# A change to a kernel

A Trainium2 kernel in Tile. Each change is traced through the code before it is run; then its result is given, and at the end why.

## The inputs

From the reference program:

~~~python
D_MODEL = 1024
BATCH = 1
SEQ = 512
DEPTH = 2
GRID_W = 64
CTX_LEN = 256
MIX_W = D_MODEL
N_MIXERS = 4
GROUP_W = MIX_W // N_MIXERS
HEAD_DIM = 64
A_HEADS = GROUP_W // HEAD_DIM
A_KV_HEADS = A_HEADS // 2
A_WINDOW = 128
A_BLOCK = 128
B_CHUNK = 128
B_GROUPS = 4
B_GROUP_W = GROUP_W // B_GROUPS
C_POOLS = (2, 4, 8, 16)
C_GROUP_W = GROUP_W // len(C_POOLS)
D_HEADS = GROUP_W // HEAD_DIM
D_WIN_ROWS = 8
D_WIN_COLS = 16
FF_DIM = ((8 * D_MODEL + 3 * 256 - 1) // (3 * 256)) * 256
ROPE_BASE = 10000.0
NORM_EPS = 1e-6
NEG_INF = -1e30
IN_WIDTHS = (A_HEADS * HEAD_DIM, A_KV_HEADS * HEAD_DIM, A_KV_HEADS * HEAD_DIM,
             GROUP_W, GROUP_W,
             GROUP_W,
             D_HEADS * HEAD_DIM, D_HEADS * HEAD_DIM, D_HEADS * HEAD_DIM)
IN_TOTAL = sum(IN_WIDTHS)
kernel_name = "hymba_style_hybrid_dit_block"
_drawn_inputs = setup_inputs
def setup_inputs(seed: int = 0) -> dict:
    key = jax.random.key(seed)
    ks = jax.random.split(key, 24)
    f32 = jnp.float32
    def nrm(k, shape, s):
        return jax.random.normal(k, shape, f32) * s
    D, L = D_MODEL, DEPTH
    return {
        "x": nrm(ks[0], (BATCH, SEQ, D), 1.0),
        "c": nrm(ks[1], (BATCH, D), 1.0),
        "ctx": nrm(ks[2], (BATCH, CTX_LEN, D), 1.0),
        "c_ctx": nrm(ks[3], (D,), 1.0),
        "w_mod": nrm(ks[4], (L, D, 6 * D), 0.5 * D ** -0.5),
        "b_mod": nrm(ks[5], (L, 6 * D), 0.02),
        "g_mix": 1.0 + nrm(ks[6], (L, D), 0.05),
        "g_ffn": 1.0 + nrm(ks[7], (L, D), 0.05),
        "w_in": nrm(ks[8], (L, D, IN_TOTAL), D ** -0.5),
        "w_out": nrm(ks[9], (L, MIX_W, D), MIX_W ** -0.5),
        "a_q_gain": 1.0 + nrm(ks[10], (L, HEAD_DIM), 0.05),
        "a_k_gain": 1.0 + nrm(ks[11], (L, HEAD_DIM), 0.05),
        "a_sink": nrm(ks[12], (L, A_HEADS), 0.5),
        "b_v_gain": 1.0 + nrm(ks[13], (L, GROUP_W), 0.05),
        "b_w_s": nrm(ks[14], (L, B_GROUPS, B_CHUNK, B_CHUNK), B_CHUNK ** -0.5),
        "b_b_s": 1.0 + nrm(ks[15], (L, B_GROUPS, B_CHUNK), 0.02),
        "c_w_pool": nrm(ks[16], (L, len(C_POOLS), C_GROUP_W, C_GROUP_W), C_GROUP_W ** -0.5),
        "c_scale": 1.0 + nrm(ks[17], (L, GROUP_W), 0.1),
        "d_q_gain": 1.0 + nrm(ks[18], (L, HEAD_DIM), 0.05),
        "d_k_gain": 1.0 + nrm(ks[19], (L, HEAD_DIM), 0.05),
        "d_rpb": nrm(ks[20], (L, D_HEADS, 2 * D_WIN_ROWS - 1, 2 * D_WIN_COLS - 1), 0.1),
        "w_gate": nrm(ks[21], (L, D, FF_DIM), D ** -0.5),
        "w_up": nrm(ks[22], (L, D, FF_DIM), D ** -0.5),
        "w_down": nrm(ks[23], (L, FF_DIM, D), FF_DIM ** -0.5),
    }
def setup_inputs(seed=0):
    import zlib
    import numpy as np
    out = dict(_drawn_inputs(seed))
    spreads = {}
    factors = {'ctx': 2.943,
     'g_mix': 3.296,
     'g_ffn': 2.693,
     'a_q_gain': 8.0,
     'a_k_gain': 8.0,
     'a_sink': 8.0,
     'b_v_gain': 7.296,
     'b_b_s': 8.0,
     'c_scale': 3.061,
     'd_q_gain': 8.0,
     'd_k_gain': 8.0,
     'd_rpb': 39.765}
    for name, (base, spread) in spreads.items():
        noise = np.random.default_rng([zlib.crc32(name.encode()), seed]).standard_normal(out[name].shape)
        drawn = base * np.exp(spread * noise) if base else spread * noise
        out[name] = __import__('jax').numpy.asarray(drawn.astype(out[name].dtype))
    for name, factor in factors.items():
        out[name] = (out[name] * factor).astype(out[name].dtype)
    return out
~~~

## The kernel

This version passes the check below. Parts that the changes do not touch are left out, as marked.

~~~python
from contextlib import ExitStack
import numpy as np
import concourse.bass as bass
from concourse import mybir
from concourse._compat import with_exitstack
F32 = mybir.dt.float32
F32R = mybir.dt.float32r
I32 = mybir.dt.int32
AF = mybir.ActivationFunctionType
OP = mybir.AluOpType
AX = mybir.AxisListType
PSUM = bass.MemoryType.PSUM
D = 1024
KT = 8
SEQ = 512
CTX = 256
NT = SEQ + CTX
# ... lines 18 to 29 stand in the diff
@with_exitstack
def hybrid_block(ctx: ExitStack, tc, t, out):
    nc = tc.nc
    V, S, G, T = nc.vector, nc.scalar, nc.gpsimd, nc.tensor
    const = ctx.enter_context(tc.tile_pool(name="const", bufs=1))
    sb = ctx.enter_context(tc.tile_pool(name="sb", bufs=1))
    small = ctx.enter_context(tc.tile_pool(name="small", bufs=4))
    psp = ctx.enter_context(tc.tile_pool(name="psp", bufs=1, space=PSUM))
    dramp = ctx.enter_context(tc.tile_pool(name="dramp", bufs=1, space=bass.MemoryType.DRAM))
    def tile(tag, shape, dtype=F32):
        return sb.tile(shape, dtype, tag=tag, name=tag, bufs=BUFS[tag])
    def psum(tag):
        return psp.tile([128, 512], F32, tag=tag, name=tag, bufs=BANKS[tag])
    ring = [tag for tag, n in BANKS.items() for _ in range(n)]
    turn = [0]
    def psum_any():
        turn[0] += 1
        return psum(ring[(turn[0] - 1) % len(ring)])
    def mm3(ps, ah, al, bh, bl, start, stop):
        T.matmul(ps, ah, bh, start=start, stop=False)
        T.matmul(ps, ah, bl, start=False, stop=False)
        T.matmul(ps, al, bh, start=False, stop=stop)
    def load_raw(src, tag):
        n = src.free_size()
        raw = tile(tag, [128, 1024])
        nc.sync.dma_start(raw[:, :n], src)
        return raw[:, :n]
    def wsplit(src):
        raw = load_raw(src, "raw")
        n = raw.free_size()
        w = tile("w", [128, 2, 1024], F32R)
        S.activation(w[:, 0, :n], raw, AF.Copy)
        V.tensor_sub(w[:, 1, :n], raw, w[:, 0, :n].bitcast(F32))
        return w
    def split_to(hi, lo, src):
        S.activation(hi, src, AF.Copy)
        V.tensor_sub(lo, src, hi.bitcast(F32))
    def rsqrt(src, n, scale, eps):
        x = small.tile([128, 8], F32, tag="rx", name="rx")[:, :n]
        y = small.tile([128, 8], F32, tag="ry", name="ry")[:, :n]
        z = small.tile([128, 8], F32, tag="rz", name="rz")[:, :n]
        V.tensor_scalar(x, src, scale, eps, op0=OP.mult, op1=OP.add)
        V.tensor_scalar(y.bitcast(I32), x.bitcast(I32), 1, None, op0=OP.logical_shift_right)
        V.tensor_scalar(y.bitcast(I32), y.bitcast(I32), -1.0, MAGIC, op0=OP.mult, op1=OP.add)
        for _ in range(3):
            V.tensor_mul(z, y, y)
            V.scalar_tensor_tensor(z, z, -0.5, x, op0=OP.mult, op1=OP.mult)
            V.scalar_tensor_tensor(y, z, 1.5, y, op0=OP.add, op1=OP.mult)
        return y
    def const_tile(name, shape, src=None, dtype=F32):
        x = const.tile(shape, dtype, name=name)
        if src is not None:
            nc.sync.dma_start(x, src)
# ... lines 83 to 129 stand in the diff
        def __init__(self, segs):
            self.n = segs[-1][1]
            self.acc = tile("row", [128, NT])
            self.first = True
        def add(self, x):
            n = self.n
            if self.first:
                S.activation(self.acc[:, :n], x[:, :n], AF.Square)
                self.first = False
                return
            sq = tile("row", [128, NT])
            S.activation(sq[:, :n], x[:, :n], AF.Square)
# ... lines 142 to 165 stand in the diff
    def attend_out(P, chunks, view):
        o = psum("po")
        n = len(chunks)
        for d0 in range(0, n, 4):
            part = chunks[d0:d0 + 4]
            pts = []
            for hh in range(2):
                pt = psum("pt")
                ptc = tile("pts", [128, 512])
                for i, (c0, lo, hi, vs) in enumerate(part):
                    T.transpose(pt[lo:hi, 128 * i:128 * i + 128] if lo == 0 else pt[:, 128 * i:128 * i + 128],
                                P[hh][:, c0:c0 + (hi if lo == 0 else 128)], ident)
                runs = []
                for i, (c0, lo, hi, vs) in enumerate(part):
# ... lines 180 to 183 left out
                for i0, i1, lo, hi in runs:
                    dst, src = ptc[lo:hi, 128 * i0:128 * i1], pt[lo:hi, 128 * i0:128 * i1]
# ... lines 186 to 190 left out
            for i, (c0, lo, hi, vs) in enumerate(part):
                for hh in range(2):
                    T.matmul(o[64 * hh:64 * hh + 64, :128], vs[hh][lo:hi], pts[hh][lo:hi, 128 * i:128 * i + 128],
                             start=d0 + i == 0, stop=d0 + i == n - 1)
        src = o[:, :128]
        if len(view.shape) == 3:
            src = src.rearrange("p (r c) -> p r c", c=16)
        S.activation(view, src, AF.Copy)
    def soft(Tt, n, m, out_cols):
        s = small.tile([128, 1], F32, tag="sum", name="sum")
        S.activation(Tt[:, :n], Tt[:, :n], AF.Exp, bias=m, scale=-1.0, accum_out=s)
        r = small.tile([128, 1], F32, tag="rs", name="rs")
        V.reciprocal(r, s)
        V.tensor_scalar(Tt[:, :out_cols], Tt[:, :out_cols], r, None, op0=OP.mult)
        return Tt[:, :out_cols]
# ... lines 206 to 226 stand in the diff
        last = l == DEPTH - 1
# ... lines 228 to 238 stand in the diff
        V.tensor_scalar(nsink, nsink, -1.0, None, op0=OP.mult)
        bvg = bc_tile("b_v_gain", 256)
        bs = const_tile("bs", [128, 4], t["bs"][l])
        csc = const_tile("csc", [128, 2], t["csc"][l])
        wpool = tile("post", [128, 2, 128])
        V.memset(wpool, 0.0)
        for j in range(2):
# ... lines 246 to 258 stand in the diff
                split_to(q4[:, :, 0], q4[:, :, 1], n_[:, 0:nq])
            if nk:
                kh4 = qk[:, nq:nq + nk].rearrange("p h (z d) -> p h z d", d=64)
                kl4 = qk[:, nq + nk:nq + 2 * nk].rearrange("p h (z d) -> p h z d", d=64)
                kb = n_[:, nq:nq + nk].unsqueeze(2).to_broadcast([128, nk, 2, 64])
                S.activation(kh4, kb, AF.Copy)
                V.tensor_sub(kl4, kb, kh4.bitcast(F32))
        grid = "p (r b c) -> p b r c"
        def post_qk(ps, b, nq, nk, gain, ng, rope, Q, K, window):
# ... lines 268 to 270 left out
            s2 = tile("post", [128, 2, nh, 64])
# ... lines 272 to 275 left out
            n_ = tile("post", [128, 2, nh, 64])
# ... lines 277 to 281 left out
                rot = tile("post", [128, 2, nh, 64])
# ... lines 283 to 291 left out
            qk = tile("st", [128, 2, nq + 2 * nk, 128], F32R)
            for i in range(2):
                split_qk(qk[:, i], n_[:, i], nq, nk)
            t0 = 128 * b
            def transposes(j0, gridded):
                pt = psum("tq")
                for h_ in range(2):
                    for i in range(2):
                        dst = pt[:, 256 * h_ + 128 * i:256 * h_ + 128 * i + 128]
                        if gridded:
                            dst = pt[:, 256 * h_:256 * h_ + 256]
                            dst = dst.rearrange("p (w i r c) -> p i r w c", w=4, i=2, r=2)[:, i]
                        T.transpose(dst, qk[:, i, j0 + h_].bitcast(F32), ident)
                return pt
            for j in range(nq // 2):
                w = window and b < 4
                pt = transposes(2 * j, w)
                if w:
                    S.activation(Q[j][:, :, :SEQ].rearrange("p h (w y x) -> p h w y x", w=4, y=2)[:, :, :, b // 2],
                                 pt.rearrange("p (h w x) -> p h w x", h=2, w=4), AF.Copy)
                else:
                    S.activation(Q[j][:, :, t0:t0 + 256], pt.rearrange("p (h x) -> p h x", h=2), AF.Copy)
# ... lines 314 to 324 stand in the diff
            for i in range(2):
                for k in range(KT):
                    u = w[k // 4].rearrange("p z (a c) -> p z a c", a=4)[:, :, k % 4, c0:c1]
                    mm3(ps[:, 256 * i:256 * i + n], lhs_nat(k, 0, b + i), lhs_nat(k, 1, b + i),
                        u[:, 0], u[:, 1], k == 0, k == KT - 1)
            return ps
        def group_units(name, g):
            return [wsplit(t[name][l, g, i]) for i in range(2)]
        tiles = (4, 0, 2)
        def d_proj(p):
            w = group_units("win_d", p)
            K = [tile("st", [128, 2, NT], F32R) for _ in range(2)]
            Q = tile("st", [128, 2, NT], F32R)
            for b in tiles:
# ... lines 339 to 375 stand in the diff
            for j in range(4):
                P = []
                for hh in range(2):
                    q = Q[:, hh, 128 * j:128 * j + 128]
                    kh, kl = K[0][:, hh], K[1][:, hh]
                    ps = psum("sc")
                    scores(ps[:, 0:256], q, kh[:, SEQ:NT], kl[:, SEQ:NT])
                    b0, b1, o0 = ((0, 3, 256), (1, 5, 0), (3, 7, 0), (5, 8, 448))[j]
                    nl = 64 * (b1 - b0)
                    scores(ps[:, 256:256 + nl], q, kh[:, :SEQ].rearrange(grid, r=8, c=8)[:, b0:b1],
                           kl[:, :SEQ].rearrange(grid, r=8, c=8)[:, b0:b1])
                    Tt = tile("T", [128, 648])
                    m1 = small.tile([128, 2], F32, tag="m1", name="m1")
                    V.tensor_tensor_reduce(Tt[:, 256:256 + nl], ps[:, 256:256 + nl], bias[hh][:, o0:o0 + nl],
                                           scale=1.0, scalar=3e38, op0=OP.add, op1=OP.min, accum_out=m1[:, 0:1])
# ... lines 391 to 411 left out
            Tt = tile("T", [128, 648])
# ... lines 413 to 429 left out
        def a_proj():
            K = [tile("st", [128, 2, NT], F32R) for _ in range(2)]
            VA = tile("row", [128, 6, 128])
# ... lines 433 to 437 left out
            Q = [tile("st", [128, 2, NT], F32R) for _ in range(2)]
# ... lines 439 to 445 left out
        def a_pair(n, p, Q, K, VA):
            P = []
            for hh in range(2):
                hd = 2 * hh + p
# ... lines 450 to 452 left out
                Tt = tile("T", [128, 648])
# ... lines 454 to 478 left out
        def b_proj():
            bu, bv = tile("st", [128, 6, 256]), tile("st", [128, 6, 256])
            mv = small.tile([128, 6, 2], F32, tag="mv", name="mv", bufs=1)
            for g, y in ((1, bv), (0, bu)):
                w = group_units("win_b", g)
                for b in tiles:
# ... lines 485 to 487 left out
                    b1 = tile("post", [128, 512])
# ... lines 489 to 494 left out
                    if g:
                        for i in (b, b + 1):
                            st = small.tile([128, 6], F32, tag="st", name="st")
# ... lines 498 to 504 left out
        def b_fin(bu, bv):
            ws = tile("post", [128, 512])
            nc.sync.dma_start(ws, t["ws"][l])
            for i0, i1 in toks:
                for g in range(4):
                    pz = psum("pj")
                    w = 64 * (i1 - i0)
                    T.matmul(pz[:, :w], ws[:, 128 * g:128 * g + 128], bv[:, i0:i1, 64 * g:64 * g + 64],
                             start=True, stop=True)
                    V.scalar_tensor_tensor(bu[:, i0:i1, 64 * g:64 * g + 64],
                                           pz[:, :w].rearrange("p (i c) -> p i c", c=64), bs[:, g:g + 1],
                                           bu[:, i0:i1, 64 * g:64 * g + 64], op0=OP.add, op1=OP.mult)
            for c in range(2):
                mix[2 + c] = tile("x", [128, NT])
                for i0, i1 in toks:
                    pt = psum("tq")
                    for i in range(i0, i1):
# ... lines 522 to 538 stand in the diff
                G.tensor_add(res[:, 1:W], y[:, 0:W - 1], y[:, 1:W])
                G.tensor_add(sA[64:128, 2:W - 1], res[64:128, 1:W - 2], res[64:128, 3:W])
            else:
                G.tensor_add(sA[:, 1:W], y[:, 0:W - 1], y[:, 1:W])
                G.tensor_add(sB[:, 2:W - 1], sA[:, 1:W - 2], sA[:, 3:W])
                G.tensor_add(res[:, 4:W - 3], sB[:, 2:W - 5], sB[:, 6:W - 1])
                G.tensor_add(sA[64:128, 8:W - 7], res[64:128, 4:W - 11], res[64:128, 12:W - 3])
            ph = tile("st", [128, 2, NT], F32R)
            for s0, s1, v in segs:
                n = s1 - s0
                o = pos[v]
                for q0, q1, src in ((0, 64, res), (64, 128, sA)):
                    for e, o1 in ((0, o), (1, o + n - 8)):
                        V.tensor_mul(src[q0:q1, o1:o1 + 8], src[q0:q1, o1:o1 + 8], edge[q0:q1, c, e])
                    V.scalar_tensor_tensor(sB[q0:q1, o:o + n], src[q0:q1, o:o + n], edge[q0:q1, c, 2, 0:1],
                                           y[q0:q1, o:o + n], op0=OP.mult, op1=OP.subtract)
                split_to(ph[:, 0, s0:s1], ph[:, 1, s0:s1], sB[:, o:o + n])
            return ph
        def c_fin(c, ph):
            mix[4 + c] = tile("x", [128, NT])
            for s0, s1, v in segs:
                n = s1 - s0
                ps = psum("pj")
                mm3(ps[:, :n], wph[:, 0, 128 * c:128 * c + 128], wph[:, 1, 128 * c:128 * c + 128],
                    ph[:, 0, s0:s1], ph[:, 1, s0:s1], True, True)
                S.activation(mix[4 + c][:, s0:s1], ps[:, :n], AF.Copy, scale=csc[:, c:c + 1])
        def d_group(p, Q, K, Vt):
            mix[6 + p] = tile("x", [128, NT])
            d_pair(p, Q, K, Vt)
            if not last:
                for i in (4, 5):
                    ctx_pair(i, Q, K[0], K[1],
                             [[Vt[:, x, 64 * hh:64 * hh + 64] for hh in range(2)] for x in (4, 5)], None, mix[6 + p])
        def a_group(p, Q, K, VA):
            mix[p] = tile("x", [128, NT])
            for n in range(4):
                a_pair(n, p, Q, K, VA)
            if not last:
                for i in (4, 5):
# ... lines 578 to 600 stand in the diff
            mh[k] = tile("h", [128, 2, NT], F32R)
            split_to(mh[k][:, 0, :ntok], mh[k][:, 1, :ntok], mix[k][:, :ntok])
        for k in range(KT):
            xs.append(load_x(t["xt"][:, k] if l == 0 else xdram[:, k]))
        def proj_out(w, nk, src, ks):
            outs = [psum_any() for _ in segs]
            for n, i in enumerate(ks):
                for (s0, s1, v), ps in zip(segs, outs):
                    mm3(ps[:, :s1 - s0], wf(w, i, 0), wf(w, i, 1), src[i][:, 0, s0:s1], src[i][:, 1, s0:s1],
                        n == 0, n == nk - 1)
            return outs
        def residual(x, outs, gate):
            for (s0, s1, v), ps in zip(segs, outs):
# ... lines 614 to 646 stand in the diff
                sq = Squares(segs)
            for mt in range(KT):
                n = b1 - b0
                w = wsplit(t["wd"][l, mt][:, b0:b1].rearrange("p k c -> p (k c)"))
                outs = proj_out(w, n, hid, range(n))
                x = xs[mt]
                residual(x, outs, per_feature(m, 5, mt))
                if final and last:
                    nc.sync.dma_start(out[:, mt], x[:, :SEQ])
# ... lines 656 to 663 stand in the diff
    c["ident"] = np.eye(128, dtype=f)
    half = 16
    inv = np.power(f(10000.0), -np.arange(half, dtype=f) / f(half)).astype(f)
    tok = np.arange(SEQ)
    pos = np.stack([tok // 64, tok % 64], 1).astype(f)
    ang = (pos[:, :, None] * inv[None, None, :]).astype(f)
    cos, sin = np.cos(ang).astype(f), np.sin(ang).astype(f)
    cosf = np.stack([cos, cos], 2).reshape(SEQ, 64)
    sinf = np.stack([-sin, sin], 2).reshape(SEQ, 64)
    c["cos"] = np.ascontiguousarray(cosf.reshape(4, 128, 64).transpose(1, 0, 2))
    c["sin"] = np.ascontiguousarray(sinf.reshape(4, 128, 64).transpose(1, 0, 2))
    q, k = np.arange(128)[:, None], np.arange(128)[None, :]
    am = np.zeros((128, 640), f)
    am[:, :128] = np.where(k >= q, 0, BIG)
    am[:, 512:] = np.where(k <= q, 0, BIG)
    c["amask"] = am
    def dm(j, b0, b1):
        cq = 16 * j + np.arange(16)
# ... lines 682 to 688 stand in the diff
        tt = np.arange(SEQ)
        cnt = np.clip(tt - w // 2 + w, 0, SEQ) - np.clip(tt - w // 2, 0, SEQ)
        r = f(w) / cnt.astype(f)
        e[i, 0], e[i, 1], e[i, 2] = r[:8], r[-8:], f(1) / f(w)
    c["edge"] = np.ascontiguousarray(np.repeat(e.reshape(2, 2, 3, 8), 64, axis=1).transpose(1, 0, 2, 3))
    return c
def _layouts(i):
    ac = np.ascontiguousarray
    L = DEPTH
    o = {}
    xt = np.concatenate([i["x"][0].T, i["ctx"][0].T], 1)
    o["xt"] = ac(xt.reshape(KT, 128, NT).transpose(1, 0, 2))
    o["cc"] = ac(np.stack([i["c"][0], i["c_ctx"]], 1).reshape(KT, 128, 2).transpose(1, 0, 2))
    cols = []
    for u in range(2):
        cols += [np.arange(512) + 512 * u, np.arange(512) + 1024 + 512 * u]
    cols += [np.arange(2048, 6144)]
# ... lines 706 to 711 stand in the diff
    w = i["w_in"].reshape(L, KT, 128, 2048)
    def tokmajor(c0):
        x = w[..., c0:c0 + 512].reshape(L, 2, 4, 128, 2, 256).transpose(0, 4, 1, 3, 2, 5)
        return ac(x.reshape(L, 2, 2, 128, 1024))
    swap = np.concatenate([np.arange(64) + 64 * h for h in (0, 2, 1, 3)])
    w = np.concatenate([w[..., swap], w[..., 256:]], -1)
    o["win_a"] = tokmajor(0)
    o["win_b"] = tokmajor(512)
    x = w[..., 1280:1792].reshape(L, 2, 4, 128, 2, 2, 128).transpose(0, 5, 1, 3, 2, 4, 6)
    o["win_d"] = ac(x.reshape(L, 2, 2, 128, 1024))
    def featmajor(x, k):
        n = x.shape[2] // 128
        x = x.reshape(L, k, 128, n, 128).transpose(0, 3, 2, 1, 4)
# ... lines 725 to 735 left out
    o["bs"] = ac(i["b_b_s"].transpose(0, 2, 1))
    o["wpool"] = ac(i["c_w_pool"].reshape(L, 2, 2, 64, 64).transpose(0, 2, 3, 1, 4))
    o["csc"] = ac(i["c_scale"].reshape(L, 2, 128).transpose(0, 2, 1))
    p = np.pad(i["d_rpb"], ((0, 0), (0, 0), (0, 0), (8, 9)))
    r, cq, kr, x = np.ogrid[:8, :16, :8, :32]
    o["rpb"] = ac(p[:, :, kr - r + 7, x - 8 - cq + 15 + 8].reshape(L, 4, 128, 8, 32))
    return o
def kernel(**inputs):
    import concourse.bacc as bacc
    import concourse.tile as tile
    from concourse.bass_utils import run_bass_kernel_spmd
    arrays = {**_layouts({k: np.asarray(v) for k, v in inputs.items()}), **_constants()}
    nc = bacc.Bacc("TRN2", target_bir_lowering=False, num_devices=1)
# ... lines 749 to 755 stand in the diff
    return np.ascontiguousarray(y.transpose(1, 0, 2).reshape(D, SEQ).T)[None]
~~~

## The check

Each version is built for the chip and then run in the instruction-level simulator with its race detector on. The run must end, and the outputs must be finite and agree with the reference within bounds. A version can fail by a data race, a semaphore race, a deadlock, NaN or inf, wrong values, a read of memory that it has not written, or a refusal by the build. The simulator fills memory that was never written with NaN and refuses most reads of bytes that still belong to an earlier tile. Tile gives a tile its slot at its first write; tiles of one tag take their slots in the order in which the code first writes them, while other ready work may be reordered; a deadlock over slots is found when the kernel is built.

## Change 1, to the kernel above

~~~diff
--- before.py
+++ after.py
@@ -18,12 +18,12 @@
 DEPTH = 2
 FFT = 22
 BLOCKS = ((0, 8), (8, 15), (15, 22))
-ORDER = (6, 7, 4, 0, 5, 1, 2, 3)
+ORDER = (4, 6, 7, 5, 0, 2, 3, 1)
 EPS = 1e-6
 BIG = 1e30
 W = 24 + NT
 BUFS = {"h": 8, "x": 8, "st": 8, "w": 3, "raw": 2, "mraw": 2, "T": 3, "pts": 2, "bias": 2, "row": 3, "post": 2,
-        "br": 1}
+        "br": 1, "rows": 1}
 BANKS = {"pj": 2, "sc": 2, "tq": 1, "pt": 1, "po": 1, "md": 1}
 MAGIC = float(0x5F3759DF)
 GELU_C = 0.7978845608028654
@@ -83,47 +83,99 @@
         return x
     cc = const_tile("cc", [128, KT, 2], t["cc"])
     ident = const_tile("ident", [128, 128], t["ident"])
-    ones = const_tile("ones", [128, 1])
+    ones = const_tile("ones", [128, 32])
     V.memset(ones, 1.0)
     cact = const_tile("cact", [128, KT, 32])
     V.memset(cact, 0.0)
     S.activation(cact[:, :, 0:2], cc, AF.Silu)
     def bcast(src, n):
         return bass.AP(tensor=src.tensor, offset=src.offset, ap=[[0, 128], [1, n]])
-    def mod_unit(u, mods):
-        m, bm, l = mods["m"], mods["bm"], mods["l"]
+    def mod_out(mods, pt, groups):
+        m, bm = mods["m"], mods["bm"]
+        for u, n, v, cols in groups:
+            for i, c in enumerate(cols):
+                b = bm[:, u, n].unsqueeze(2).to_broadcast([128, 4, v]) if i == 0 else m[:, u, n, :, 0:v]
+                V.tensor_tensor(m[:, u, n, :, 0:v], pt[:, :, c], b, op=OP.add)
+    def transposed(rows, n):
+        pt = psum("md").rearrange("p (s q) -> p s q", q=128)
+        for s in range(n):
+            T.transpose(pt[:, s, :], rows[:, 128 * s:128 * s + 128], ident)
+        return pt
+    def mod_unit(u, mods, tag="mraw"):
         ps = psum("md")
         for kk in range(4):
-            raws = [load_raw(t["wmod"][l, u, 2 * kk + i], "mraw") for i in range(2)]
+            raws = [load_raw(t["wmod"][mods["l"], u, 2 * kk + i], tag) for i in range(2)]
             for i in range(2):
                 for n in range(2):
                     j = 2 * i + n
                     T.matmul(ps[32 * j:32 * j + 32, :], cact[:, 2 * kk + i, :],
                              raws[i][:, 512 * n:512 * n + 512], start=kk == 0, stop=kk == 3)
-        rows = tile("mraw", [128, 512])
+        rows = tile("rows", [128, 512])
         S.activation(rows, ps, AF.Copy)
+        pt = transposed(rows, 4)
+        mod_out(mods, pt, [(u, n, 2, (slice(32 * n, 32 * n + 2), slice(64 + 32 * n, 66 + 32 * n))) for n in range(2)])
+    def mod_vector(units, mods, v):
+        accs = []
+        for ui, u in enumerate(units):
+            both = [(n, i) for n in range(2) for i in range(v)]
+            acc = {}
+            for n, i in both:
+                acc[n, i] = tile("T" if len(accs) < 2 else "pts", [128, 512])
+                accs.append(acc[n, i])
+            for k in range(KT):
+                raw = load_raw(t["wmod"][mods["l"], u, k], "mraw")
+                for n, i in both:
+                    src, c = raw[:, 512 * n:512 * n + 512], cact[:, k, i:i + 1]
+                    if k == 0:
+                        V.tensor_scalar(acc[n, i], src, c, None, op0=OP.mult)
+                    else:
+                        V.scalar_tensor_tensor(acc[n, i], src, c, acc[n, i], op0=OP.mult, op1=OP.add)
+                yield
+        ps = psum("md")
+        for j, x in enumerate(accs):
+            T.matmul(ps[32 * j:32 * j + 32, :], ones, x, start=True, stop=True)
+        rows = tile("rows", [128, 512])
+        S.activation(rows[:32 * len(accs)], ps[:32 * len(accs)], AF.Copy)
+        yield
         pt = psum("md").rearrange("p (s q) -> p s q", q=128)
+        r = 32 * len(accs)
         for s in range(4):
-            T.transpose(pt[:, s, :], rows[:, 128 * s:128 * s + 128], ident)
-        for n in range(2):
-            V.tensor_tensor(m[:, u, n], pt[:, :, 32 * n:32 * n + 2],
-                            bm[:, u, n].unsqueeze(2).to_broadcast([128, 4, 2]), op=OP.add)
-            V.tensor_tensor(m[:, u, n], m[:, u, n], pt[:, :, 64 + 32 * n:64 + 32 * n + 2], op=OP.add)
+            T.transpose(pt[:, s, :r], rows[:r, 128 * s:128 * s + 128], ident[:r, :r])
+        mod_out(mods, pt, [(u, n, v, (slice(64 * ui * (2 - v) + 32 * n * v, 64 * ui * (2 - v) + 32 * n * v + 32 * v, 32),))
+                           for ui, u in enumerate(units) for n in range(2)])
+        yield
+    def mod_slab(k, mods, bg):
+        m, bm, l = mods["m"], mods["bm"], mods["l"]
+        ps = psum("md")
+        for i in range(2):
+            raw = load_raw(t["wslab"][k, i], "st")
+            for j in range(4):
+                T.matmul(ps[32 * j:32 * j + 32, :256], cact[:, 4 * i + j, :], raw[:, 256 * j:256 * j + 256],
+                         start=i == 0, stop=i == 1)
+        rows = tile("rows", [128, 512])
+        S.activation(rows[:, :256], ps[:, :256], AF.Copy)
+        pt = transposed(rows, 2)
+        red = small.tile([128, 2, 2], F32, tag="red", name="red")
+        V.tensor_reduce(red, pt[:, 0:2].rearrange("p s (j x) -> p s x j", x=32)[:, :, 0:2], axis=AX.X, op=OP.add)
+        V.tensor_scalar(m[:, k // 4, 0, k % 4], red[:, 0], bm[:, k // 4, 0, k % 4:k % 4 + 1], None, op0=OP.add)
+        V.tensor_scalar(mods["a"][:, 0, k], red[:, 1], mods["g"][:, 0, k:k + 1], bg[:, k:k + 1],
+                        op0=OP.mult, op1=OP.add)
     def new_mod(l):
         return {"l": l, "m": const.tile([128, 6, 2, 4, 2], F32, name=f"mod{l}"),
                 "bm": const_tile(f"bm{l}", [128, 6, 2, 4], t["bmod"][l]),
                 "g": const_tile(f"g{l}", [128, 2, KT], t["gains"][l]),
                 "a": const.tile([128, 2, KT, 2], F32, name=f"a{l}")}
-    def mod_mix(mods, h):
-        mod_unit(h, mods)
-        V.scalar_tensor_tensor(mods["a"][:, 0, 4 * h:4 * h + 4], mods["m"][:, h, 1], 1.0,
-                               mods["g"][:, 0, 4 * h:4 * h + 4].unsqueeze(2).to_broadcast([128, 4, 2]),
-                               op0=OP.add, op1=OP.mult)
-    def mod_ffn(mods):
-        mod_unit(4, mods)
-        V.scalar_tensor_tensor(mods["a"][:, 1], mods["m"][:, 4].rearrange("p n s v -> p (n s) v"), 1.0,
-                               mods["g"][:, 1].unsqueeze(2).to_broadcast([128, KT, 2]),
-                               op0=OP.add, op1=OP.mult)
+    def mod_gain(mods, i, v=2):
+        a, m = mods["a"], mods["m"]
+        if i:
+            V.scalar_tensor_tensor(a[:, 1, :, 0:v], m[:, 4].rearrange("p n s v -> p (n s) v")[:, :, 0:v], 1.0,
+                                   mods["g"][:, 1].unsqueeze(2).to_broadcast([128, KT, v]),
+                                   op0=OP.add, op1=OP.mult)
+            return
+        for h in range(2):
+            V.scalar_tensor_tensor(a[:, 0, 4 * h:4 * h + 4], m[:, h, 1], 1.0,
+                                   mods["g"][:, 0, 4 * h:4 * h + 4].unsqueeze(2).to_broadcast([128, 4, 2]),
+                                   op0=OP.add, op1=OP.mult)
     segs_all = ((0, SEQ, 0), (SEQ, NT, 1))
     segs_lat = ((0, SEQ, 0),)
     class Squares:
@@ -142,24 +194,26 @@
             V.tensor_add(self.acc[:, :n], self.acc[:, :n], sq[:, :n])
     def norm_scale(sq, segs):
         n = segs[-1][1] // 128
-        ps = psum_any()
+        ps = psum("tq")
         for i in range(n):
-            T.matmul(ps[:, i:i + 1], sq.acc[:, 128 * i:128 * i + 128], ones, start=True, stop=True)
+            T.matmul(ps[:, i:i + 1], sq.acc[:, 128 * i:128 * i + 128], ones[:, 0:1], start=True, stop=True)
         r = rsqrt(ps[:, :n], n, 1.0 / D, EPS)
-        bc = [psum_any() for _ in segs]
-        for i in range(n):
-            T.matmul(bc[i // 4][:, 128 * (i % 4):128 * (i % 4) + 128],
-                     r[:, i:i + 1].to_broadcast([128, 128]), ident, start=True, stop=True)
-        return bc
-    def norm_apply(x, bc, segs, a, sh):
+        out = tile("row", [128, NT])
+        for (s0, s1, v), tag in zip(segs, ("po", "pt")):
+            bc = psum(tag)
+            for i in range(s0 // 128, s1 // 128):
+                T.matmul(bc[:, 128 * i - s0:128 * i - s0 + 128], r[:, i:i + 1].to_broadcast([128, 128]), ident,
+                         start=True, stop=True)
+            S.activation(out[:, s0:s1], bc[:, :s1 - s0], AF.Copy)
+        return out
+    def norm_apply(x, r, a, sh):
         h = tile("h", [128, 2, NT], F32R)
-        u = tile("row", [128, NT])
-        for (s0, s1, v), b in zip(segs, bc):
-            V.scalar_tensor_tensor(u[:, s0:s1], x[:, s0:s1], a[:, v:v + 1], b[:, :s1 - s0],
-                                   op0=OP.mult, op1=OP.mult)
-            S.activation(h[:, 0, s0:s1], u[:, s0:s1], AF.Identity, bias=sh[:, v:v + 1])
-            V.scalar_tensor_tensor(h[:, 1, s0:s1], u[:, s0:s1], sh[:, v:v + 1],
-                                   h[:, 0, s0:s1].bitcast(F32), op0=OP.add, op1=OP.subtract)
+        for s0, s1, v in segs_all:
+            u = x[:, s0:s1]
+            V.scalar_tensor_tensor(u, u, a[:, v:v + 1], r[:, s0:s1], op0=OP.mult, op1=OP.mult)
+            S.activation(h[:, 0, s0:s1], u, AF.Identity, bias=sh[:, v:v + 1])
+            V.scalar_tensor_tensor(h[:, 1, s0:s1], u, sh[:, v:v + 1], h[:, 0, s0:s1].bitcast(F32),
+                                   op0=OP.add, op1=OP.subtract)
         return h
     def per_feature(m, u, k):
         return m[:, u, k // 4, k % 4]
@@ -206,21 +260,22 @@
     def scores(ps, q, kh, kl):
         T.matmul(ps, q, kh, start=True, stop=False)
         T.matmul(ps, q, kl, start=False, stop=True)
-    mods = [new_mod(0), None]
-    mod_mix(mods[0], 0)
+    mods = [new_mod(0), new_mod(1)]
+    bg = const_tile("bg", [128, KT])
+    V.scalar_tensor_tensor(bg.rearrange("p (h s) -> p h s", h=2), mods[0]["bm"][:, 0:2, 1], 1.0,
+                           mods[0]["g"][:, 0].rearrange("p (h s) -> p h s", h=2), op0=OP.add, op1=OP.mult)
     def load_x(src):
         x = tile("x", [128, NT])
         nc.sync.dma_start(x[:, :src.shape[1]], src)
         return x
     xs = [load_x(t["xt"][:, k]) for k in range(KT)]
-    mod_mix(mods[0], 1)
     sq = Squares(segs_all)
     for x in xs:
         sq.add(x)
     cosT = const_tile("cosT", [128, 4, 64], t["cos"])
     sinT = const_tile("sinT", [128, 4, 64], t["sin"])
     amask = const_tile("amask", [128, 640], t["amask"])
-    dmask = const_tile("dmask", [128, 640], t["dmask"])
+    dmask = const_tile("dmask", [128, 10, 8], t["dmask"])
     edge = const_tile("edge", [128, 2, 3, 8], t["edge"])
     xdram = dramp.tile([128, KT, SEQ], F32, name="xdram")
     for l in range(DEPTH):
@@ -228,11 +283,12 @@
         segs = segs_lat if last else segs_all
         ntok = segs[-1][1]
         m, a = mods[l]["m"], mods[l]["a"]
-        def bc_tile(name, n):
-            x = const_tile(name, [128, n])
+        def bc_tile(name, n, tag=None):
+            x = tile(tag, [128, n]) if tag else const_tile(name, [128, n])
             nc.sync.dma_start(x, bcast(t[name][l], n))
             return x
-        gaq, gak, gd, gdk = [bc_tile(n, 64) for n in ("a_q_gain", "a_k_gain", "d_q_gain", "d_k_gain")]
+        gaq, gak, gd = [bc_tile(n, 64) for n in ("a_q_gain", "a_k_gain", "d_q_gain")]
+        gdk = bc_tile("d_k_gain", 64, "br")
         V.tensor_scalar(gaq, gaq, -0.125, None, op0=OP.mult)
         V.scalar_tensor_tensor(gd, gd, -0.125, gdk, op0=OP.mult, op1=OP.mult)
         nsink = bc_tile("a_sink", 4)
@@ -246,13 +302,12 @@
             nc.sync.dma_start(wpool[64 * j:64 * j + 64, :, 64 * j:64 * j + 64], t["wpool"][l, j])
         wph = const.tile([128, 2, 256], F32R, name="wph")
         split_to(wph[:, 0], wph[:, 1], wpool.rearrange("p a b -> p (a b)"))
-        bc = norm_scale(sq, segs_all)
-        h = [norm_apply(xs[k], bc, segs_all, a[:, 0, k], m[:, k // 4, 0, k % 4]) for k in range(KT)]
+        r = norm_scale(sq, segs_all)
+        h = []
         def lhs_nat(k, z, i):
             return h[k][:, z, 128 * i:128 * i + 128]
         def wf(w, k, z):
             return w[:, z, 128 * k:128 * k + 128]
-        grid = "p (r b c) -> p b r c"
         def split_qk(qk, n_, nq, nk):
             if nq:
                 q4 = qk[:, 0:nq].rearrange("p h (z d) -> p h z d", d=64)
@@ -314,11 +369,7 @@
             if nk:
                 for z in range(2):
                     pt = transposes(nq + 2 * z, False)
-                    src, dst = pt.rearrange("p (h x) -> p h x", h=2), K[z][:, :, t0:t0 + 256]
-                    if z:
-                        V.tensor_copy(dst, src)
-                    else:
-                        S.activation(dst, src, AF.Copy)
+                    S.activation(K[z][:, :, t0:t0 + 256], pt.rearrange("p (h x) -> p h x", h=2), AF.Copy)
         def tok_proj(w, b, c0, c1):
             ps = psum("pj")
             n = c1 - c0
@@ -339,37 +390,45 @@
                 nq = 0 if (last and b == 4) else 2
                 ps = tok_proj(w, b, 128 - 64 * nq, 256)
                 post_qk(ps, b, nq, 2, gd, nq, False, [Q], K, True)
-            w = wsplit(t["win_dv"][l, p])
+            return Q, K
+        def feat_units(name, g):
+            return wsplit(t[name][l, g])
+        def feat_proj(ws, sgs, tags, start=False):
+            pss = [[psum(tag) for tag in tg] for tg in tags]
+            for k in range(KT):
+                if start:
+                    if l == 0:
+                        mod_slab(k, mods[0], bg)
+                    h.append(norm_apply(xs[k], r, a[:, 0, k], m[:, k // 4, 0, k % 4]))
+                for w, sg, ps_ in zip(ws, sgs, pss):
+                    for (s0, s1, v), ps in zip(sg, ps_):
+                        mm3(ps[:, :s1 - s0], wf(w, k, 0), wf(w, k, 1), h[k][:, 0, s0:s1], h[k][:, 1, s0:s1],
+                            k == 0, k == KT - 1)
+            return pss
+        def d_values(pss):
             vt = tile("row", [128, NT])
-            for s0, s1 in ((SEQ, NT), (0, SEQ)):
-                ps = psum("pj")
-                for k in range(KT):
-                    mm3(ps[:, :s1 - s0], wf(w, k, 0), wf(w, k, 1), h[k][:, 0, s0:s1], h[k][:, 1, s0:s1],
-                        k == 0, k == KT - 1)
-                if s0:
-                    S.activation(vt[:, s0:s1], ps[:, :s1 - s0], AF.Copy)
-                    continue
-                src = ps.rearrange(grid, r=8, c=8)
-                dst = vt[:, :SEQ].rearrange("p (b r c) -> p b r c", b=8, r=8)
-                S.activation(dst[:, 0:6], src[:, 1:7], AF.Copy)
-                V.tensor_copy(dst[:, 6:8], src[:, 0:8:7])
+            S.activation(vt[:, SEQ:NT], pss[1][:, :CTX], AF.Copy)
+            src = pss[0].rearrange(grid, r=8, c=8)
+            dst = vt[:, :SEQ].rearrange("p (b r c) -> p b r c", b=8, r=8)
+            S.activation(dst[:, 0:6], src[:, 1:7], AF.Copy)
+            V.tensor_copy(dst[:, 6:8], src[:, 0:8:7])
             Vt = tile("row", [128, 6, 128])
             for i0, i1 in ((4, 6), (0, 4)):
                 pt = psum("tq")
                 for i in range(i0, i1):
                     T.transpose(pt[:, 128 * (i - i0):128 * (i - i0) + 128], vt[:, 128 * i:128 * i + 128], ident)
-                V.tensor_copy(Vt[:, i0:i1], pt[:, :128 * (i1 - i0)].rearrange("p (i c) -> p i c", c=128))
-            return Q, K, Vt
+                S.activation(Vt[:, i0:i1], pt[:, :128 * (i1 - i0)].rearrange("p (i c) -> p i c", c=128), AF.Copy)
+            return Vt
         mix = [None] * KT
         def bias_tiles(hd):
             br = tile("br", [128, 8, 32])
             nc.sync.dma_start(br, t["rpb"][l, hd])
             b = tile("bias", [128, 640])
             bv = br.rearrange("p r (b c) -> p b r c", b=4)
-            for o0, b0, b1 in ((0, 0, 4), (256, 1, 4), (448, 0, 3)):
-                n = 64 * (b1 - b0)
-                G.tensor_sub(b[:, o0:o0 + n].rearrange("p (b r c) -> p b r c", r=8, c=8),
-                             dmask[:, o0:o0 + n].rearrange("p (b r c) -> p b r c", r=8, c=8), bv[:, b0:b1])
+            b4 = b.rearrange("p (b r c) -> p b r c", r=8, c=8)
+            for o, b0, b1 in ((0, 0, 4), (4, 1, 4), (7, 0, 3)):
+                n = b1 - b0
+                G.tensor_sub(b4[:, o:o + n], dmask[:, o:o + n].unsqueeze(2).to_broadcast([128, n, 8, 8]), bv[:, b0:b1])
             return b
         def d_pair(p, Q, K, Vt):
             bias = [bias_tiles(2 * p + hh) for hh in range(2)]
@@ -522,17 +581,11 @@
                         T.transpose(pt[:, 128 * (i - i0):128 * (i - i0) + 128], bu[:, i, 128 * c:128 * c + 128], ident)
                     S.activation(mix[2 + c][:, 128 * i0:128 * i1], pt[:, :128 * (i1 - i0)], AF.Copy, scale=0.5)
         pos = {0: 8, 1: 16 + SEQ}
-        def c_proj(c):
-            w = wsplit(t["win_c"][l, c])
+        def c_pool(c, pss):
             b1, b2 = tile("st", [128, 2, W]), tile("st", [128, 2, W])
             y, sA = b1[:, 0], b1[:, 1]
             sB, res = b2[:, 0], b2[:, 1]
             G.memset(y, 0.0)
-            pss = [psum("pj") for _ in segs]
-            for k in range(KT):
-                for (s0, s1, v), ps in zip(segs, pss):
-                    mm3(ps[:, :s1 - s0], wf(w, k, 0), wf(w, k, 1), h[k][:, 0, s0:s1], h[k][:, 1, s0:s1],
-                        k == 0, k == KT - 1)
             for (s0, s1, v), ps in zip(segs, pss):
                 S.activation(y[:, pos[v]:pos[v] + s1 - s0], ps[:, :s1 - s0], AF.Copy)
             if c == 0:
@@ -578,23 +631,29 @@
                     ctx_pair(i, Q[p], K[0], K[1],
                              [[VA[:, x, 64 * hh:64 * hh + 64] for hh in range(2)] for x in (4, 5)],
                              nsink[:, p:p + 3:2], mix[p])
-        ph = [c_proj(0)]
-        d0 = d_proj(0)
+        pss = feat_proj([feat_units("win_c", 0), feat_units("win_c", 1), feat_units("win_dv", 0)],
+                        [segs, segs, segs_all], [("pj", "pj"), ("sc", "sc"), ("po", "pt")], True)
+        ph = [c_pool(c, pss[c]) for c in range(2)]
+        v0 = d_values(pss[2])
+        q0 = d_proj(0)
         c_fin(0, ph[0])
-        d_group(0, *d0)
-        d1 = d_proj(1)
-        mod_unit(2, mods[l])
-        d_group(1, *d1)
-        ph.append(c_proj(1))
+        c_fin(1, ph[1])
+        d_group(0, *q0, v0)
+        q1 = d_proj(1)
+        v1 = d_values(feat_proj([feat_units("win_dv", 1)], [segs_all], [("pj", "pj")])[0])
+        if not last:
+            mod_unit(4, mods[l])
+            mod_gain(mods[l], 1)
+        d_group(1, *q1, v1)
         ga = a_proj()
-        mod_unit(3, mods[l])
+        if not last:
+            mod_unit(2, mods[l])
         a_group(0, *ga)
-        c_fin(1, ph[1])
         gb = b_proj()
-        mod_ffn(mods[l])
+        b_fin(*gb)
+        if not last:
+            mod_unit(3, mods[l])
         a_group(1, *ga)
-        b_fin(*gb)
-        mod_unit(5, mods[l])
         mh = [None] * KT
         xs = []
         for k in ORDER:
@@ -614,33 +673,60 @@
                 V.scalar_tensor_tensor(x[:, s0:s1], ps[:, :s1 - s0], gate[:, v:v + 1], x[:, s0:s1],
                                        op0=OP.mult, op1=OP.add)
         sq = Squares(segs)
+        h = []
         for mt in range(KT):
             w = wsplit(t["wout"][l, mt])
             outs = proj_out(w, KT, mh, ORDER)
-            residual(xs[mt], outs, per_feature(m, 2, mt))
-            sq.add(xs[mt])
-        if not last:
-            mods[1] = new_mod(1)
-            mod_mix(mods[1], 0)
-        bc = norm_scale(sq, segs)
-        h = [norm_apply(xs[k], bc, segs, a[:, 1, k], per_feature(m, 3, k)) for k in range(KT)]
+            x = xs[mt]
+            residual(x, outs, per_feature(m, 2, mt))
+            sq.add(x)
+            hk = tile("st", [128, 2, NT + 2], F32R)
+            for s0, s1, v in segs:
+                av = a[:, 1, mt, v:v + 1]
+                S.activation(hk[:, 0, s0:s1], x[:, s0:s1], AF.Copy, scale=av)
+                V.scalar_tensor_tensor(hk[:, 1, s0:s1], x[:, s0:s1], av, hk[:, 0, s0:s1].bitcast(F32),
+                                       op0=OP.mult, op1=OP.subtract)
+            sh = per_feature(m, 3, mt)
+            split_to(hk[:, 0, ntok:ntok + 2], hk[:, 1, ntok:ntok + 2], sh[:, 0:1].to_broadcast([128, 2]) if last else sh)
+            h.append(hk)
+        r = norm_scale(sq, segs)
+        cuts = ((0, 256, 0), (256, SEQ, 0)) if last else segs_all
+        e0 = cuts[-1][1] - cuts[-1][0]
+        def steps():
+            if not last:
+                yield from mod_vector((5,), mods[0], 2)
+                yield from mod_vector((0,), mods[1], 2)
+                yield from mod_vector((1,), mods[1], 2)
+                mod_gain(mods[1], 0)
+                yield from mod_vector((3, 4), mods[1], 1)
+                mod_gain(mods[1], 1, 1)
+                yield from mod_vector((5,), mods[1], 1)
+        work = steps()
         for b0, b1 in BLOCKS:
             hid = []
             for ft in range(b0, b1):
                 gu = [wsplit(t["wg"][l, ft]), wsplit(t["wu"][l, ft])]
-                gps, ups = [psum_any() for _ in segs], [psum_any() for _ in segs]
+                gps, ups = [psum_any() for _ in cuts], [psum_any() for _ in cuts]
                 for w, pss in zip(gu, (gps, ups)):
                     for k in range(KT):
-                        for (s0, s1, v), ps in zip(segs, pss):
-                            mm3(ps[:, :s1 - s0], w[:, 0, 128 * k:128 * k + 128], w[:, 1, 128 * k:128 * k + 128],
-                                h[k][:, 0, s0:s1], h[k][:, 1, s0:s1], k == 0, k == KT - 1)
-                hd = tile("st", [128, 2, NT], F32R)
-                for (s0, s1, v), g_, u_ in zip(segs, gps, ups):
+                        for (s0, s1, v), ps in zip(cuts, pss):
+                            e = s1 + 2 if s1 == ntok else s1
+                            mm3(ps[:, :e - s0], wf(w, k, 0), wf(w, k, 1), h[k][:, 0, s0:e], h[k][:, 1, s0:e],
+                                k == 0, k == KT - 1)
+                sh = small.tile([128, 2, 2], F32, tag="sh", name="sh")
+                V.tensor_copy(sh[:, 0], gps[-1][:, e0:e0 + 2])
+                V.tensor_copy(sh[:, 1], ups[-1][:, e0:e0 + 2])
+                hd = tile("h", [128, 2, NT], F32R)
+                for (s0, s1, v), g_, u_ in zip(cuts, gps, ups):
                     n = s1 - s0
-                    sg = tile("post", [128, 512])
-                    S.activation(sg[:, :n], g_[:, :n], AF.Silu)
-                    V.tensor_mul(sg[:, :n], sg[:, :n], u_[:, :n])
-                    split_to(hd[:, 0, s0:s1], hd[:, 1, s0:s1], sg[:, :n])
+                    sg, up = tile("post", [128, 512])[:, :n], tile("post", [128, 512])[:, :n]
+                    V.tensor_mul(sg, g_[:, :n], r[:, s0:s1])
+                    S.activation(sg, sg, AF.Silu, bias=sh[:, 0, v:v + 1])
+                    V.tensor_mul(up, u_[:, :n], r[:, s0:s1])
+                    V.scalar_tensor_tensor(up, up, sh[:, 1, v:v + 1], sg, op0=OP.add, op1=OP.mult)
+                    split_to(hd[:, 0, s0:s1], hd[:, 1, s0:s1], up)
+                for _ in range(3):
+                    next(work, None)
                 hid.append(hd)
             final = b1 == FFT
             if final:
@@ -656,8 +742,10 @@
                 elif final:
                     sq.add(x)
                     nc.sync.dma_start(xdram[:, mt], x[:, :SEQ])
-            if b0 == 0 and not last:
-                mod_mix(mods[1], 1)
+        if not last:
+            for _ in work:
+                pass
+            mod_unit(2, mods[1], "st")
 def _constants():
     f = np.float32
     c = {}
@@ -682,7 +770,7 @@
         start = np.clip(cq - 8, 0, 48)[:, None, None]
         col = 8 * np.arange(b0, b1)[:, None] + np.arange(8)
         x = np.where((col[None] >= start) & (col[None] < start + 16), 0, BIG).astype(f)
-        return np.broadcast_to(x[None, :, :, None, :], (8, 16, b1 - b0, 8, 8)).reshape(128, -1)
+        return np.broadcast_to(x[None], (8, 16, b1 - b0, 8)).reshape(128, -1, 8)
     c["dmask"] = np.concatenate([dm(1, 1, 5), dm(0, 0, 3), dm(3, 5, 8)], 1)
     e = np.ones((4, 3, 8), f)
     for i, w in enumerate((2, 4, 8, 16)):
@@ -706,6 +794,8 @@
     cols = np.concatenate(cols)
     wm = i["w_mod"][:, :, cols].reshape(L, KT, 128, 6, 1024)
     o["wmod"] = ac(wm.transpose(0, 3, 1, 2, 4))
+    x = i["w_mod"][0, :, :2048].reshape(2, 4, 128, 2, KT, 128)
+    o["wslab"] = ac(x.transpose(4, 0, 2, 1, 3, 5).reshape(KT, 2, 128, 1024))
     o["bmod"] = ac(i["b_mod"][:, cols].reshape(L, 6, 2, 4, 128).transpose(0, 4, 1, 2, 3))
     g = np.stack([i["g_mix"], i["g_ffn"]], 1).reshape(L, 2, KT, 128)
     o["gains"] = ac(g.transpose(0, 3, 1, 2))
@@ -749,7 +839,7 @@
     t = {n: nc.dram_tensor(f"in_{n}", a.shape, mybir.dt.from_np(a.dtype), kind="ExternalInput").ap()
          for n, a in arrays.items()}
     out = nc.dram_tensor("out", (128, KT, SEQ), F32, kind="ExternalOutput").ap()
-    with tile.TileContext(nc) as tc:
+    with tile.TileContext(nc, schedule_with_timeline_sim=True) as tc:
         hybrid_block(tc, t, out)
     r = run_bass_kernel_spmd(nc, [{f"in_{n}": a for n, a in arrays.items()}], core_ids=[0])
     y = np.asarray(r.results[0]["out"])
~~~

### Trace

1. Hunks in order.
- `ORDER` permuted; new tag "rows" (1 slot).
- `ones` is [128,32]; new `mod_out`, `transposed`, `mod_vector` (tags T, pts, mraw, bank md), `mod_slab` (tag st, md), `mod_gain`.
- `norm_scale` uses tq, po, pt and returns an SBUF "row" tile; `norm_apply` overwrites x in place.
- Both `new_mod` calls come first; `bg`; `dmask` is [128,10,8]; `gdk` moves to tag br.
- The outer `grid` is dropped; K copies go to ScalarE; `feat_proj`, `d_values`, `c_pool` are split out; six banks are open at the start.
- The `mod_unit` calls are reordered under `if not last`; FFN inputs move to "st", `hd` to "h"; two shift columns are appended; `steps()` is interleaved.
- Host side: `dm`, `wslab`, a `TileContext` option.

2. Writers of `m` and `a`.
- Layer 0: `mod_slab` writes `m[:, k // 4, 0, k % 4]` and `a[:, 0, k]` before `norm_apply` for the same k. Units 4, 2 and 3 precede the w_out loop. Unit 5 takes 8+2 = 10 yields at 3 per ft, so it ends at ft 3, before `residual(... 5, mt)` after ft 7.
- Layer 1: units 0, 1 (v=2), 3, 4, 5 (v=1), and unit 2 from the final `mod_unit(2, mods[1], "st")`. That is 10+10+10+18+10 = 58 yields against 66 calls.
- In the last layer `segs` has only v=0, `av` is column 0 and the shift is `sh[:, 0:1]`. The unwritten v=1 columns are never read.

3. Columns in `mod_vector`. For v=2 the rows are 32·(2n+i), and the slice `64n : 64n+64 : 32` picks i=0,1. For v=1 with two units the rows are 32·(2ui+n), and the slice starts at `64ui+32n` with one element. For (5,), v=1, r=64, columns 0 and 32 lie inside the written `:r`. At most two T and two pts tiles are live, within 3 and 2.

4. `mod_slab`. `wslab` axes (i, j, p, n, kt, c) become (kt, i, p, j, n, c), so columns 256j.. hold shift and scale for contraction tile 4i+j, matching `cact[:, 4 * i + j, :]`. The four groups lie in four quadrants of md. The Trainium skill, PSUM — Partial Sum Buffer, states that groups in different quadrants of a bank are independent. The reduce sums over j, and `red[:,1]*g + (bm+1)*g` equals the old gain.

5. Can "st" (8 slots) jam? The mixer start holds b1 and b2 twice, ph twice, K, K, Q and qk. `split_to(ph...)` for c=0 frees the first b1, b2 without needing a later tile, so the peak stays at or below 8. In the FFN the eight `hk` fill the tag. The final `mod_unit(..., "st")` needs slots only after the last gate and up matmuls. The eight `mh` are released by the end of w_out, before the first `hd`. Blocks hold 8, 7 and 7 `hd`.

6. Tag "row" (3 slots), at the mixer start: `sq.acc`, then `r`, `vt`, `Vt`. `acc` ends at the norm matmuls and `r` at k=7. In the final block `r` is dead after ft 21, which leaves room for `acc` and `sq`. Three slots suffice.

7. Banks in `feat_proj`: pj×2, sc×2, po, pt, with md taken by `mod_slab`. `norm_scale` has already copied po and pt out. In the last layer `zip(sg, ps_)` leaves the second pj and sc tiles unwritten, so they take no slot.

8. Ring against md in the FFN. The ring is pj, pj, sc, sc, tq, pt, po, md, and each ft takes 4.
- Layer 0: w_out takes 16 turns, so ft 0 starts at 0 and ft 1 gets tq, pt, po, md. The `ps = psum("md")` of `mod_vector` is fully written and copied before the next yield. `pt` opens and closes in one step.
- Down projections take 16 turns each. Block 2 starts at 16+32+16 = 64, block 3 at 64+28+16 = 108 ≡ 4, always a multiple of 4.
- Layer 1 starts at 16+88+48 = 152 ≡ 0; w_out adds 8, and block steps keep the alignment. The ring asks for no tag beyond its count within one ft.

9. Tag "post" (2 slots): `sg` and `up` are live together per cut, and the next cut waits on `split_to(..., up)`, which needs nothing later. For br (1 slot), `gdk` is read once at the layer start, before `bias_tiles` needs the slot.

10. Is x still needed after the in-place norm? `xs = []` is followed by `load_x(t["xt"][:, k] if l == 0 else xdram[:, k])`. The store `dma_start(xdram[:, mt], x[:, :SEQ])` reads x before the next layer overwrites it, and Tile tracks that pair through the tile. The context columns of layer 1 come from the live x tiles, fully written in layer 0.

11. FFN algebra. The gate is r·W(x·a) + W·sh. The extra columns lie at `ntok:ntok+2`. With cuts (512,768), e=770 gives 258 output columns and `e0`=256. With the last-layer cuts (256,512), e=514 again gives 258 columns and e0=256. `sh[:,0,v]` is the bias of segment v. In layer 0 the cut (0,512) has s1≠ntok and fills exactly 512 columns. All counts are even and within one bank. Each VectorE operation has at most one PSUM tensor input; in `mod_out` it is `pt`, with `b` in SBUF.

12. `dmask`: the blocks are 4+3+3 = 10, and offsets 0, 4, 7 times 64 give 0, 256, 448, the `o0` values in `d_pair`. The second `grid =` before `post_qk` survives, so the name is still bound.

13. SBUF bytes per partition.
- sb pool: h 49152; x 24576; st 8 × 6336 (`[128,2,W]`, W=792, larger than the 6160 of `hk`) = 50688; w 24576; raw 8192; mraw 8192; T 3×2592 = 7776; pts 4096; bias 5120; row 9216; post 4096; br 1024; rows 2048. The sum is 198752.
- const pool: cc 64, ident 512, ones 128, cact 1024, mod 768, bm 384, g 128, a 256, bg 32, cos and sin 2048, amask 2560, dmask 320, edge 192, gaq, gak, gd 768, nsink 32, bvg 1024, bs 32, csc 32, wph 2048. The sum is 12352.
- small pool, printed tags: rx, ry, rz, sum, rs, m1, st, red, sh at 128 each, mv 64: 1216.
- The total is 212320. The Trainium skill, SBUF — State Buffer, gives about 208 KiB usable, so about 500 bytes remain.
- Growth: rows +2048, ones +96, bg +32, red and sh +256, against dmask −2240 and gdk −256, a net of −64. Small tags in the omitted lines are not counted, and they are unchanged.

14. Weighing. No slot cycle, unwritten read or index error was found in the printed lines. The space margin is thin, but the change shrinks the total slightly. The riskiest new access is the read of `m` for layer 1 with only v=0 written, closed by `sh[:, 0:1].to_broadcast([128, 2]) if last else sh` and `segs_lat`. A build refusal of a new operand form, or a slot deadlock under the new scheduling option, remains possible but is not shown. The forecast is a pass.

Verdict before the run: it passes the check (chance of passing: 62 in 100).

### Result

The version passed the check.

## Why change 1 passed

A near version read memory that it had not written, or went out of bounds:

~~~text
RuntimeError: Attempt to read data for sbuf tensor mod1_84 (id: 14) accessed memory that's partially uninitialized
~~~

From that version to this one:

~~~diff
--- before.py
+++ after.py
@@ -166,9 +166,9 @@
                 "g": const_tile(f"g{l}", [128, 2, KT], t["gains"][l]),
                 "a": const.tile([128, 2, KT, 2], F32, name=f"a{l}")}
-    def mod_gain(mods, i):
+    def mod_gain(mods, i, v=2):
         a, m = mods["a"], mods["m"]
         if i:
-            V.scalar_tensor_tensor(a[:, 1], m[:, 4].rearrange("p n s v -> p (n s) v"), 1.0,
-                                   mods["g"][:, 1].unsqueeze(2).to_broadcast([128, KT, 2]),
+            V.scalar_tensor_tensor(a[:, 1, :, 0:v], m[:, 4].rearrange("p n s v -> p (n s) v")[:, :, 0:v], 1.0,
+                                   mods["g"][:, 1].unsqueeze(2).to_broadcast([128, KT, v]),
                                    op0=OP.add, op1=OP.mult)
             return
@@ -687,5 +687,6 @@
                 V.scalar_tensor_tensor(hk[:, 1, s0:s1], x[:, s0:s1], av, hk[:, 0, s0:s1].bitcast(F32),
                                        op0=OP.mult, op1=OP.subtract)
-            split_to(hk[:, 0, ntok:ntok + 2], hk[:, 1, ntok:ntok + 2], per_feature(m, 3, mt))
+            sh = per_feature(m, 3, mt)
+            split_to(hk[:, 0, ntok:ntok + 2], hk[:, 1, ntok:ntok + 2], sh[:, 0:1].to_broadcast([128, 2]) if last else sh)
             h.append(hk)
         r = norm_scale(sq, segs)
@@ -699,5 +700,5 @@
                 mod_gain(mods[1], 0)
                 yield from mod_vector((3, 4), mods[1], 1)
-                mod_gain(mods[1], 1)
+                mod_gain(mods[1], 1, 1)
                 yield from mod_vector((5,), mods[1], 1)
         work = steps()
~~~

The easiest place to break is `mods[1]["m"]`, the tensor named `mod1`. `mod_vector((3, 4), mods[1], 1)` and `mod_vector((5,), mods[1], 1)` pass `v` = 1, so `mod_out` writes only `m[:, u, n, :, 0:v]`, column 0. Column 1 of units 3, 4 and 5 is never written. The deciding rule comes from the message: the simulator refuses most reads that cover unwritten bytes, whether or not the result is used.

The near version read column 1 in two places. `mod_gain(mods[1], 1)` read all of `m[:, 4]`, and the last layer's `split_to` read both columns of `per_feature(m, 3, mt)`. The message names `mod1_84` and not the instruction. The `mod_gain` read is likely the one met, since it comes first, inside layer 0's feed-forward loop.

This version closes the first with `mod_gain(mods[1], 1, 1)` and the `[:, :, 0:v]` slices, and the second with `sh[:, 0:1].to_broadcast([128, 2]) if last else sh`. Unit 5 is read only as `gate[:, v:v + 1]`, with v = 0 in `segs_lat`. The two-column reads survive for layer 0, where `mod_unit(4, mods[l])` and `mod_unit(3, mods[l])` write both columns first.

In the near version the unwritten column appears to feed only values the last layer never uses, so harm on a chip is doubtful (not run).

The trace in hindsight. Steps 2 and 14 decided it by listing the writers of `m` and naming layer 1's unwritten column as the main risk. "The unwritten v=1 columns are never read" holds, but the step cited only `segs`, `av` and the shift. It never tested the read of `m[:, 4]` in `mod_gain`, likely the near version's first failure, closed by `mod_gain(mods[1], 1, 1)`. Step 8 assumed that left-out lines never call `psum_any`. Step 13's margin of about 500 bytes rested on 32-byte padding, on shared `const` tags across layers and on uncounted small tags. The result settles space, operand legality at the build, and slot deadlock under the new scheduling option.

To carry over. When a change narrows a producer to write only part of a tile (here column 0 of `m` through `0:v`), list every reader of that tile, derived quantities such as `mod_gain` included, and check that each slice is narrowed to match. The simulator refuses most such wider reads even when the extra values go unused.
